# A change to a kernel

A Trainium2 kernel in Tile for eight cores. Each change is traced through the code before it is run; then its result is given, and at the end why.

## The inputs

From the reference program:

~~~python
D_MODEL = 1024
BATCH = 1
SEQ = 256
DEPTH = 2
CHUNK = 64
HEAD_DIM = 64
BLOCK_Q = 128
EPS = 1e-6
A_HEADS = 8
A_KV_HEADS = 2
WINDOW = 128
WINDOW_CHUNKS = WINDOW // CHUNK
B_HEADS = 8
C_HEADS = 8
N_BRANCHES = 3
A_Q = A_HEADS * HEAD_DIM
A_KV = A_KV_HEADS * HEAD_DIM
B_W = B_HEADS * HEAD_DIM
C_W = C_HEADS * HEAD_DIM
IN_SIZES = (A_Q, A_KV, A_KV, B_W, B_W, B_W, B_HEADS, C_W, C_W, C_W, N_BRANCHES * D_MODEL)
IN_COLS = sum(IN_SIZES)
FORGET_OFF = A_Q + 2 * A_KV + 3 * B_W
PEER_HEADS = 8
PEER_NKEYS = 128
PEER_EXPERTS = PEER_NKEYS * PEER_NKEYS
PEER_DKEY = 128
PEER_TOPK = 16
PEER_BLOCK = 128
ADA_PARTS = 6
kernel_name = "chunk_causal_hybrid_gated_mixers_peer"
_drawn_inputs = setup_float32
def setup_float32(seed: int = 0) -> dict:
    key = jax.random.key(0)
    ks = jax.random.split(key, 24)
    f32 = jnp.float32
    D, L = D_MODEL, DEPTH
    def nrm(k, shape, scale):
        return jax.random.normal(k, shape, f32) * scale
    col_scale = jnp.ones((IN_COLS,), f32).at[FORGET_OFF:FORGET_OFF + B_HEADS].set(0.1)
    return {
        'x': nrm(ks[0], (BATCH, SEQ, D), 1.0),
        'c': nrm(ks[1], (BATCH, D), 1.0),
        'w_ada': nrm(ks[2], (L, D, ADA_PARTS * D), 0.5 * D ** -0.5),
        'b_ada': nrm(ks[3], (L, ADA_PARTS * D), 0.02),
        'norm1_g': 1.0 + nrm(ks[4], (L, D), 0.02),
        'w_in': nrm(ks[5], (L, D, IN_COLS), D ** -0.5) * col_scale,
        'b_gate': nrm(ks[6], (L, N_BRANCHES, D), 0.02),
        'q_norm_a': 1.0 + nrm(ks[7], (L, HEAD_DIM), 0.02),
        'k_norm_a': 1.0 + nrm(ks[8], (L, HEAD_DIM), 0.02),
        'sinks': nrm(ks[9], (L, A_HEADS), 0.5),
        'q_norm_b': 1.0 + nrm(ks[10], (L, HEAD_DIM), 0.02),
        'k_norm_b': 1.0 + nrm(ks[11], (L, HEAD_DIM), 0.02),
        'b_forget': 2.0 + 4.0 * jax.random.uniform(ks[12], (L, B_HEADS), f32),
        'w_out_a': nrm(ks[13], (L, A_Q, D), A_Q ** -0.5),
        'w_out_b': nrm(ks[14], (L, B_W, D), B_W ** -0.5),
        'w_out_c': nrm(ks[15], (L, C_W, D), C_W ** -0.5),
        'w_out': nrm(ks[16], (L, D, D), D ** -0.5),
        'norm2_g': 1.0 + nrm(ks[17], (L, D), 0.02),
        'w_query': nrm(ks[18], (L, D, PEER_HEADS * PEER_DKEY), D ** -0.5),
        'q_norm_peer': 1.0 + nrm(ks[19], (L, PEER_DKEY), 0.02),
        'sub_keys_1': nrm(ks[20], (L, PEER_HEADS, PEER_NKEYS, PEER_DKEY // 2), (PEER_DKEY // 2) ** -0.5),
        'sub_keys_2': nrm(ks[21], (L, PEER_HEADS, PEER_NKEYS, PEER_DKEY // 2), (PEER_DKEY // 2) ** -0.5),
        'expert_u': nrm(ks[22], (L, PEER_EXPERTS, D), D ** -0.5),
        'expert_v': nrm(ks[23], (L, PEER_EXPERTS, D), 0.5),
    }
def setup_float32(seed=0):
    import zlib
    import numpy as np
    out = dict(_drawn_inputs(seed))
    spreads = {}
    factors = {'norm1_g': 5.408,
     'b_gate': 8.0,
     'q_norm_a': 8.0,
     'k_norm_a': 8.0,
     'sinks': 7.264,
     'q_norm_b': 8.0,
     'k_norm_b': 8.0,
     'norm2_g': 3.197,
     'q_norm_peer': 3.22}
    for name, (base, spread) in spreads.items():
        noise = np.random.default_rng([zlib.crc32(name.encode()), seed]).standard_normal(out[name].shape)
        drawn = base * np.exp(spread * noise) if base else spread * noise
        out[name] = jnp.asarray(drawn.astype(out[name].dtype))
    for name, factor in factors.items():
        out[name] = (out[name] * factor).astype(out[name].dtype)
    return out
def setup_inputs():
    return {k: jnp.asarray(v).astype(jnp.bfloat16) for k, v in setup_float32(0).items()}
~~~

## The kernel

This version passes the check below. Parts that the changes do not touch are left out, as marked.

~~~python
import numpy as np
import ml_dtypes
from concourse import mybir
import concourse.bass as bass
F32 = mybir.dt.float32
BF = mybir.dt.bfloat16
F16 = mybir.dt.float16
U32 = mybir.dt.uint32
AF = mybir.ActivationFunctionType
OP = mybir.AluOpType
AX = mybir.AxisListType
GROUPS = [list(range(8))]
EPS = 1e-6
D = 1024
OFF_QA, OFF_KA, OFF_VA = 0, 512, 640
OFF_QB, OFF_KB, OFF_VB, OFF_FB = 768, 1280, 1792, 2304
OFF_QC, OFF_KC, OFF_VC, OFF_GL = 2312, 2824, 3336, 3848
NEG = -1e30
def input_shard_spec():
    m8 = ("core_a", "core_b", "hbm")
    return {
        "expert_u": (None, m8, None),
        "expert_v": (None, m8, None),
        "sub_keys_1": (None, m8, None, None),
        "sub_keys_2": (None, m8, None, None),
    }
def _constants():
    bf = ml_dtypes.bfloat16
    q = np.arange(128)
    ab = np.full((8, 128, 384), NEG, np.float32)
# ... lines 31 to 33 left out
        for tb, c0, nk in ((0, 0, 128), (1, 128, 256)):
# ... lines 35 to 49 left out
    iota8 = np.repeat(np.arange(128, dtype=np.float32), 8)[None, :].repeat(128, 0)
    i16 = np.tile(np.arange(16, dtype=np.float32), (128, 1))
    pack = np.concatenate([ident, tri3, triT, cm, bm, i16, -np.ones((128, 128), np.float32)], 1).astype(bf)
    idx7 = np.tile(np.arange(128, dtype=np.uint32), (128, 4))
# ... lines 54 to 56 left out
    pos = np.tile(pos.astype(np.uint32), (128, 2))
    c32 = np.concatenate([ident, triT, -np.ones((128, 128), np.float32)], 1)
    return pack, ab.astype(bf), c32, ident.astype(np.float16), iota8.astype(np.float16), np.concatenate([idx7, pos], 1).astype(np.uint32)
def kernel(tc, ins, outs):
    nc = tc.nc
    out = outs[0]
    V, S, P = nc.vector, nc.scalar, nc.tensor
    pack_np, ab_np, c32_np, id16_np, iota8_np, ints_np = _constants()
    d_pack = nc.inline_tensor(pack_np, name="cpack")
    d_ab = nc.inline_tensor(ab_np, name="cab")
    d_iota8 = nc.inline_tensor(iota8_np, name="ciota")
    d_c32 = nc.inline_tensor(c32_np, name="cc32")
    d_id16 = nc.inline_tensor(id16_np, name="cid16")
    d_ints = nc.inline_tensor(ints_np, name="cints")
    pid = nc.sync.partition_id()
    def ds(a, n):
        return bass.ds(a, n)
    import contextlib
    es = contextlib.ExitStack()
    with es:
        cst = es.enter_context(tc.sbuf_pool(name="cst", bufs=1))
        wts = es.enter_context(tc.sbuf_pool(name="wts", bufs=1))
        sb = es.enter_context(tc.sbuf_pool(name="sb", bufs=1))
        ps = es.enter_context(tc.psum_pool(name="ps", bufs=1))
# ... lines 81 to 84 left out
        def tl(shape, dt, tag, pool=None, bufs=None):
            t = shared.get(tag, tag)
            bufs = nbuf.get(t, bufs)
            kw = {} if bufs is None else {"bufs": bufs}
            return (pool or sb).tile(list(shape), dt, name=tag, tag=t, **kw)
        def pg(shape, dt=F32):
            return ps.tile(list(shape), dt, name="pg", tag="pg", bufs=4)
        def pu(shape, dt=F32):
            return ps.tile(list(shape), dt, name="pu", tag="pu", bufs=2)
        def pv(shape, dt=F32):
            return ps.tile(list(shape), dt, name="pv", tag="pv", bufs=2)
        def mm(o, l, r, start, stop, skip=False):
            P.matmul(o, lhsT=l, rhs=r, start=start, stop=stop, skip_group_check=skip)
        ET = mybir.EngineType
        es.enter_context(tc.manual_schedule(engines={ET.PE, ET.Activation, ET.DVE, ET.SP}))
        def xch(dst, src, **kw):
            with tc.collective(replica_groups=GROUPS, shared_outs=[dst], sems=1) as cc:
                (recv,) = cc.sems
                inc = cc.remote_dma_broadcast_einops(dst, src, remote_sem=recv, **kw)
                cc.wait_inc(recv, inc, acquire=[dst])
        W = [dict(), dict()]
        def load_c(l):
            w = wts.tile([128, 8, 128], BF, name="w_c", tag="w_c")
            src = ins["w_in"][l].rearrange("(k p) c -> p k c", p=128)
            nc.sync.dma_start(out=w[:, :, 0:64], in_=src[:, :, ds(pid * 64 + OFF_QC, 64)])
            nc.sync.dma_start(out=w[:, :, 64:128], in_=src[:, :, ds(pid * 64 + OFF_KC, 64)])
            return w
        def load_nat(l):
            w = wts.tile([128, 8, 449], BF, name="w_nat", tag="w_nat")
            src = ins["w_in"][l].rearrange("(k p) c -> p k c", p=128)
            kvh = nc.sync.snap(pid // 4)
            for c0, off in ((0, pid * 64 + OFF_QA), (64, kvh * 64 + OFF_KA), (128, pid * 64 + OFF_QB), (192, pid * 64 + OFF_KB),
                            (257, kvh * 64 + OFF_VA), (321, pid * 64 + OFF_VB), (385, pid * 64 + OFF_VC)):
                nc.sync.dma_start(out=w[:, :, c0:c0 + 64], in_=src[:, :, ds(off, 64)])
            nc.sync.dma_start(out=w[:, :, 256:257], in_=src[:, :, ds(pid + OFF_FB, 1)], allow_slow_non_contiguous=True)
            return w
        def load_gate(l):
            w = wts.tile([128, 8, 384], BF, name="w_gate", tag="w_gate")
            src = ins["w_in"][l].rearrange("(k p) c -> p k c", p=128)
            for b in range(3):
                nc.sync.dma_start(out=w[:, :, b * 128:(b + 1) * 128], in_=src[:, :, ds(pid * 128 + OFF_GL + b * 1024, 128)])
            return w
        def load_abc(l):
            w = wts.tile([64, 3, 8, 128], BF, name="w_abc", tag="w_abc")
            for b, n in enumerate(("w_out_a", "w_out_b", "w_out_c")):
                nc.sync.dma_start(out=w[:, b], in_=ins[n][l].rearrange("(h p) c -> p h c", p=64)[:, :, ds(pid * 128, 128)])
            return w
        def load_wo(l):
            w = wts.tile([128, 1024], BF, name="w_o", tag="w_o")
            nc.sync.dma_start(out=w[:], in_=ins["w_out"][l][ds(pid * 128, 128), :])
            return w
        def load_wq(l):
            w = wts.tile([128, 8, 128], BF, name="w_q", tag="w_q")
            nc.sync.dma_start(out=w[:], in_=ins["w_query"][l].rearrange("(k p) c -> p k c", p=128)[:, :, ds(pid * 128, 128)])
            kk = wts.tile([128, 2, 64], BF, name="kk", tag="kk")
            nc.sync.dma_start(out=kk[:, 0], in_=ins["sub_keys_1"][l, 0])
            nc.sync.dma_start(out=kk[:, 1], in_=ins["sub_keys_2"][l, 0])
            return w, kk
        bulk = []
        def bulk_dma(**kw):
            i = nc.sync.dma_start(**kw).ins
            if len(bulk) >= 2:
                tc.add_manual_dep(i, bulk[-2].name, mybir.DependencyInfo(mybir.DependencyClass.Sync, mybir.DependencyReason.DATA),
                                  reason="few bulk loads in flight")
            bulk.append(i)
        def load_u(l, i):
            u = wts.tile([128, 4, 1024], BF, name="u_st", tag="u_st", bufs=2)
            for q in range(2):
                e0 = 512 * i + 256 * q
                bulk_dma(out=u[:, 2 * q:2 * q + 2], in_=ins["expert_u"][l, e0:e0 + 256, :].rearrange("(a p) d -> p a d", p=128))
            W[l].setdefault("u", []).append(u)
        def load_v(l, i):
            if i == 0:
                W[l]["v"] = wts.tile([128, 16, 1024], BF, name="v_w", tag="v_w")
            for q in range(2):
                j = 4 * i + 2 * q
                bulk_dma(out=W[l]["v"][:, j:j + 2], in_=ins["expert_v"][l, 128 * j:128 * j + 256, :].rearrange("(a p) d -> p a d", p=128))
# ... lines 162 to 164 left out
        def load_ada(i):
            l, base, per, off = ada_spec[i]
            t = wts.tile([128, 8, 256], BF, name="ada", tag="ada", bufs=2)
            nc.sync.dma_start(out=t[:], in_=wada[l].rearrange("(k p) c -> p k c", p=128)[:, :, ds(pid * per + base + off, 256)])
            adas.append(t)
        S.preload_act_table_set("natural_log_exp_and_others")
        cp = tl([128, pack_np.shape[1]], BF, "cp", cst)
        c32 = tl([128, 384], F32, "c32", cst)
        vr = tl([64, 128], BF, "vr", cst)
# ... lines 174 to 176 left out
        id16 = tl([128, 128], F16, "id16", cst)
# ... lines 178 to 189 left out
        xsn = wts.tile([128, 2, 1024], F32, name="xsn", tag="u_st", bufs=2)
        nc.scalar.dma_start(out=xnat[:], in_=ins["x"][0].rearrange("(b p) d -> p b d", p=128))
        nc.scalar.dma_start(out=c32[:], in_=d_c32[:, :])
        load_ada(0)
        nc.sync.dma_start(out=vr[0:2, :], in_=ins["b_ada"][0][ds(pid * 256, 256)].rearrange("(a b) -> a b", b=128))
        nc.gpsimd.dma_start(out=vr[2:18, :], in_=ins["norm1_g"][:, :].rearrange("l (a b) -> (l a) b", b=128))
        nc.gpsimd.dma_start(out=cp[:, 0:128], in_=d_pack[:, 0:128])
        W[0]["c"] = load_c(0)
        W[0]["nat"] = load_nat(0)
        nc.sync.dma_start(out=cp[:, 128:], in_=d_pack[:, 128:])
        nc.gpsimd.dma_start(out=vr[18:34, :], in_=ins["norm2_g"][:, :].rearrange("l (a b) -> (l a) b", b=128))
        nc.gpsimd.dma_start(out=vr[40:42, :], in_=ins["q_norm_peer"][:, :])
        for i, n in enumerate(("q_norm_a", "k_norm_a", "q_norm_b", "k_norm_b")):
            nc.gpsimd.dma_start(out=vr[42 + 2 * i:44 + 2 * i, 0:64], in_=ins[n][:, :])
        ab = tl([128, 384], BF, "ab", cst)
        nc.sync.dma_start(out=ab[:], in_=d_ab[ds(pid, 1), :, :].rearrange("o p k -> p (o k)"))
        xown = tl([32, 1024], BF, "xown", cst)
        nc.sync.dma_start(out=xown[:], in_=ins["x"][0][ds(pid * 32, 32), :])
        for l in range(2):
            nc.sync.dma_start(out=vr[34 + 3 * l:37 + 3 * l, :], in_=ins["b_gate"][l][:, ds(pid * 128, 128)])
        nc.sync.dma_start(out=vr[50:54, :], in_=ins["b_ada"][0][ds(pid * 512 + 2048, 512)].rearrange("(a b) -> a b", b=128))
        nc.sync.dma_start(out=vr[54:60, :], in_=ins["b_ada"][1][ds(pid * 768, 768)].rearrange("(a b) -> a b", b=128))
        snk = tl([128, 2, 2], BF, "snk", cst)
        for l in range(2):
            nc.sync.dma_start(out=snk[:, l, 0:1], in_=ins["sinks"][l:l + 1, ds(pid, 1)].partition_broadcast(128))
            nc.sync.dma_start(out=snk[:, l, 1:2], in_=ins["b_forget"][l:l + 1, ds(pid, 1)].partition_broadcast(128))
        nc.sync.dma_start(out=id16[:], in_=d_id16[:, :])
        W[0]["gate"] = load_gate(0)
        def warm(n):
            wp = ps.tile([128, 512], F32, name="pu", tag="pu", bufs=2)
            for _ in range(n):
                mm(wp[:], wrm[:, 0:128], wrm[:], True, True)
        warm(16)
        ones_r = tl([128, 128], BF, "ones_r", cst)
        V.memset(ones_r[:], 1.0 / 1024.0)
# ... lines 225 to 237 left out
        def flush():
            while pend:
                pend.pop(0)()
        def fill(n=1):
            for _ in range(n):
                flush()
                if fillers:
                    fillers.pop(0)()
        def add_u_fillers(l, uT, idx):
            for i in idx:
                for a in range(4):
                    def f(i=i, a=a):
                        u = W[l]["u"][i]
                        pt = pu([128, 8, 128], BF)
                        for k in range(8):
                            P.transpose(pt[:, k], u[:, a, k * 128:(k + 1) * 128], ident)
                        e0 = (4 * i + a) * 128
                        def ev():
                            nev[0] += 1
                            (V.tensor_copy if nev[0] % 2 and not act_only[0] else S.copy)(uT[:, :, e0:e0 + 128], pt[:])
                        pend.append(ev)
                    fillers.append(f)
# ... lines 260 to 270 left out
        for b in range(2):
            S.activation(junk[:], xnat[:, b], AF.Square, accum_out=ss0[:, b:b + 1])
            S.activation(r0[:, b:b + 1], ss0[:, b:b + 1], AF.Ln, scale=1.0 / D, bias=eps_t[:])
            S.activation(r0[:, b:b + 1], r0[:, b:b + 1], AF.Exp, scale=-0.5)
            V.tensor_scalar(xsn[:, b], xnat[:, b], r0[:, b:b + 1], None, OP.mult)
        pts = []
        for kq in range(4):
            pt = pg([128, 2, 256])
            for k in range(2):
                for b in range(2):
                    P.transpose(pt[:, k, b * 128:(b + 1) * 128], xsn[:, b, (kq * 2 + k) * 128:(kq * 2 + k + 1) * 128], id32)
            pts.append(pt)
        load_ada(1)
        load_u(0, 0)
        W[0]["abc"] = load_abc(0)
        W[0]["wo"] = load_wo(0)
        load_ada(2)
        load_u(0, 1)
        W[0]["wq"], W[0]["kk"] = load_wq(0)
        ints = tl([128, ints_np.shape[1]], U32, "ints", cst)
        nc.sync.dma_start(out=ints[:], in_=d_ints[:, :])
        iota8 = tl([128, 128, 8], F16, "iota8", cst)
        nc.sync.dma_start(out=iota8[:], in_=d_iota8[:, :].rearrange("p (i t) -> p i t", t=8))
        load_ada(3)
        load_ada(4)
        vt_p = pv([128, 64], BF)
        P.transpose(vt_p[:, 0:18], vr[0:18, :], cp[0:18, 0:18])
        vt0 = tl([128, 18], F32, "vt0", cst)
        V.tensor_copy(vt0[:], vt_p[:, 0:18])
        def matvec(i, bias, dst):
            w = adas[i]
            p = pv([128, 2, 2])
            for j in range(2):
                for k in range(8):
                    mm(p[:, j], w[:, k, j * 128:(j + 1) * 128], sil[:, k], k == 0, k == 7)
            V.tensor_tensor(dst, p[:, :, 0], bias, OP.add)
            V.tensor_tensor(dst, p[:, :, 1], dst, OP.add)
        modA_s = tl([128, 2], F32, "modA_s", cst)
        matvec(0, vt0[:, 0:2], modA_s[:])
        modA = tl([128, 8, 2], F32, "modA", cst)
        xch(modA[:], modA_s[:], repeat="R p f -> S p R f")
        mA = modA[:].rearrange("p r j -> p (r j)")
        n1g = vt0[:, 2:18].rearrange("p (l k) -> p l k", l=2)
        mods = [dict(), dict()]
        a1 = tl([128, 8], F32, "a1_0", cst)
        V.scalar_tensor_tensor(a1[:], mA[:, 8:16], 1.0, n1g[:, 0], OP.add, OP.mult)
        mods[0]["a1"], mods[0]["sh1"] = a1[:], mA[:, 0:8]
        hT0 = tl([128, 8, 256], F16, "hTm")
        hT0lo = tl([128, 8, 256], F16, "hTlo")
        for kt in range(8):
            h32 = tl([128, 256], F32, "h32", bufs=2)
            S.activation(h32[:], pts[kt // 2][:, kt % 2, :], AF.Identity, scale=mods[0]["a1"][:, kt:kt + 1], bias=mods[0]["sh1"][:, kt:kt + 1])
            V.tensor_copy(hT0[:, kt, :], h32[:])
            V.tensor_tensor(hT0lo[:, kt, :], h32[:], hT0[:, kt, :], OP.subtract)
        vt = tl([128, 60], F32, "vt", cst)
        n2g = vt[:, 18:34].rearrange("p (l k) -> p l k", l=2)
        nbg = tl([128, 6], F32, "nbg", cst)
        qnp = vt[:, 40:42]
        gqk = tl([64, 2, 4], F32, "gqk", cst)
        snf = tl([128, 2, 2], F32, "snf", cst)
        nsn = tl([128, 2, 2], F32, "nsn", cst)
        xT = tl([128, 8, 32], F32, "xT", cst)
        def small_vectors():
            vt_p2 = pg([128, 64], BF)
            P.transpose(vt_p2[:, 0:60], vr[0:60, :], cp[0:60, 0:60])
            px = pg([128, 8, 32], BF)
            for k in range(8):
                P.transpose(px[:, k], xown[:, k * 128:(k + 1) * 128], cp[0:32, 0:32])
            V.tensor_copy(vt[:], vt_p2[:, 0:60])
            V.tensor_scalar(nbg[:], vt[:, 34:40], -1.0, None, OP.mult)
            for i in range(4):
                V.tensor_scalar(gqk[:, :, i], vt[0:64, 42 + 2 * i:44 + 2 * i], 0.125 if i % 2 == 0 else 1.0, None, OP.mult)
            V.tensor_copy(snf[:], snk[:])
            V.tensor_scalar(nsn[:], snk[:], -1.0, None, OP.mult)
            V.tensor_copy(xT[:], px[:])
        mp0_s = tl([128, 4], F32, "mp0_s", cst)
        mp1_s = tl([128, 6], F32, "mp1_s", cst)
        mp0 = tl([128, 8, 4], F32, "mp0", cst)
        mp1 = tl([128, 8, 6], F32, "mp1", cst)
        def mods0():
            m0 = tl([128, 32], F32, "m0", cst)
            V.tensor_copy(m0[:].rearrange("p (r j) -> p r j", j=4), mp0[:])
            mods[0].update(g1=m0[:, 0:8], sh2=m0[:, 8:16], sc2=m0[:, 16:24], g2=m0[:, 24:32])
            a = tl([128, 8], F32, "a2_0", cst)
            V.scalar_tensor_tensor(a[:], mods[0]["sc2"], 1.0, n2g[:, 0], OP.add, OP.mult)
            mods[0]["a2"] = a[:]
        def mods1():
            m1 = tl([128, 48], F32, "m1", cst)
            V.tensor_copy(m1[:].rearrange("p (r j) -> p r j", j=6), mp1[:])
            mods[1].update(sh1=m1[:, 0:8], sc1=m1[:, 8:16], g1=m1[:, 16:24], sh2=m1[:, 24:32], sc2=m1[:, 32:40], g2=m1[:, 40:48])
            for n, sc_, gg in (("a1", "sc1", n1g[:, 1]), ("a2", "sc2", n2g[:, 1])):
                a = tl([128, 8], F32, n + "_1", cst)
                V.scalar_tensor_tensor(a[:], mods[1][sc_], 1.0, gg, OP.add, OP.mult)
                mods[1][n] = a[:]
        def bc_t(v, n=32):
            return v.unsqueeze(2).broadcast_to([128, 8, n])
        def norm_own(a, sh):
            sq = tl([128, 8, 32], BF, "sq")
            S.activation(sq[:], xT[:], AF.Square)
            xa = tl([128, 8, 32], F32, "xa")
            V.tensor_tensor(xa[:], xT[:], bc_t(a), OP.mult)
            p = pg([128, 32])
            for k in range(8):
                mm(p[:], ones_r[:], sq[:, k], k == 0, k == 7)
            rs = tl([128, 32], F32, "rs")
            S.activation(rs[:], p[:], AF.Ln, bias=eps_t[:])
            S.activation(rs[:], rs[:], AF.Exp, scale=-0.5)
            V.tensor_tensor(xa[:], xa[:], rs[:].unsqueeze(1).broadcast_to([128, 8, 32]), OP.mult)
            ho = tl([128, 8, 32], F16, "ho")
            V.tensor_tensor(ho[:], xa[:], bc_t(sh), OP.add)
            return ho
        def gather_h(ho):
            hT = tl([128, 8, 8, 32], F16, "hT")
            xch(hT[:].rearrange("p r k t -> p r (k t)"), ho[:].rearrange("p k t -> p (k t)"), repeat="R p f -> S p R f")
            return hT
        def keys(l):
            pk = pg([128, 128], BF)
            P.transpose(pk[:], W[l]["kk"][:].rearrange("p a d -> p (a d)"), ident)
            V.tensor_copy(bds[l][0:64, 0:128], pk[0:64, :])
            V.tensor_copy(bds[l][64:128, 128:256], pk[64:128, :])
        def mixers(l, hr, extra):
            w = W[l]
            HT = F32 if l == 0 else F16
            idh = id32 if l == 0 else id16
            pc = pv([128, 256])
            if l == 0:
                nat = [pu([128, 449]) for b in range(2)]
                for k in range(8):
                    for i, h_ in enumerate((hT0, hT0lo)):
                        mm(pc[:], w["c"][:, k, :], h_[:, k, :], k + i == 0, k == 7 and i == 1, True)
                        n = 449 if i == 0 else 257
                        for b in range(2):
                            mm(nat[b][:, 0:n], h_[:, k, 128 * b:128 * b + 128], w["nat"][:, k, 0:n], k + i == 0, k == 7 and i == 1, True)
                hg = lambda k: hT0[:, k, :]
                small_vectors()
                early0()
            else:
                hT = tl([128, 8, 256], F16, "hTm")
                for q in range(2):
                    V.tensor_copy(hT[:, :, q * 128:(q + 1) * 128].rearrange("p k (r t) -> p r k t", t=32), hr[:, 4 * q:4 * q + 4])
                for k in range(8):
                    mm(pc[:], w["c"][:, k, :], hr[:, :, k, :], k == 0, k == 7)
                nat = [pg([128, 449]) for b in range(2)]
                for k in range(8):
                    mm(nat[0][:], hT[:, k, 0:128], w["nat"][:, k, :], k == 0, k == 7)
                hg = lambda k: hT[:, k, :]
            qkc = tl([64, 2, 256], HT, "qkc")
            S.activation(qkc[:, 0], pc[0:64, :], AF.Copy, scale=8.0 ** -0.5)
            V.tensor_scalar(qkc[:, 1], pc[64:128, :], 8.0 ** -0.5, None, OP.mult)
            pz = pv([128, 384])
            mm(pz[:], ident, cmask, True, False, True)
            mm(pz[:, 0:256], qkc[:, 1, 0:128], qkc[:, 0, :], False, False, True)
            mm(pz[:, 256:384], qkc[:, 1, 128:256], qkc[:, 0, 128:256], False, False, True)
            if l == 1:
                for k in range(8):
                    mm(nat[1][:], hT[:, k, 128:256], w["nat"][:, k, :], k == 0, k == 7)
            az = tl([128, 384], F32, "az")
            sq = tl([128, 2, 256], F32, "sqn")
            ss = tl([128, 2, 4], F32, "ssn")
# ... lines 430 to 432 left out
            def norm_b(b):
                S.activation(sq[:, b], nat[b][:, 0:256], AF.Square)
                V.tensor_reduce(ss[:, b], sq[:, b].rearrange("p (g d) -> p g d", d=64), AX.X, OP.add)
                V.tensor_scalar(fx[:, b:b + 1], nat[b][:, 256:257], snf[:, l, 1:2], None, OP.add)
                S.activation(rs[:, b], ss[:, b], AF.Ln, scale=1.0 / 64, bias=eps_t[:])
                S.activation(rs[:, b], rs[:, b], AF.Exp, scale=-0.5)
                V.tensor_tensor(qk[:, b], nat[b][:, 0:256].rearrange("p (g d) -> p g d", d=64),
                                rs[:, b].unsqueeze(2).broadcast_to([128, 4, 64]), OP.mult)
# ... lines 441 to 457 left out
            for i2 in (1, 0):
# ... lines 459 to 462 left out
                pqs[i2] = pq
            tr_, no_ = (tri32, no32) if l == 0 else (triT, nones)
            mm(pz[:, 0:256], tr_, lr[:, 0:256], False, False, True)
            mm(pz[:, 128:256], no_, lr[:, 256:384], False, False, True)
            mm(pz[:, 256:384], tr_, lr[:, 256:384], False, True, True)
            aT = tl([128, 384], F16, "aT")
            S.activation(aT[:], pz[:], AF.Exp)
            nx = tl([128, 2], F32, "nx")
            V.tensor_scalar(nx[:], fx[:], -1.0, 0.0, OP.mult, OP.max)
            V.tensor_tensor(nx[:], nx[:], fa[:], OP.add)
            hi = tl([128, 2], F16, "lfhi")
            V.tensor_copy(hi[:], nx[:])
# ... lines 475 to 484 left out
            def gate_mm(b):
                p = pv([128, 256])
                for k in range(8):
                    mm(p[:], w["gate"][:, k, b * 128:(b + 1) * 128], hg(k), k == 0, k == 7)
                return p
            def gate_act(b, p):
                S.activation(gt[:, b], p[:], AF.Exp, scale=-1.0, bias=nbg[:, 3 * l + b:3 * l + b + 1])
                S.activation(gt[:, b], gt[:, b], AF.Ln, bias=one_t[:])
                S.activation(gt[:, b], gt[:, b], AF.Exp, scale=-1.0)
            ys = [tl([64, 256], F16, "ys%d" % b) for b in range(3)]
            yd = [tl([64, 8, 256], F16, "yd%d" % b) for b in range(3)]
            def pv_mul(b, aT_):
                py = pg([64, 256])
                mm(py[:], vv[:, 0, b * 64:(b + 1) * 64], aT_[:, 0:256], True, False)
                mm(py[:, 128:256], vv[:, 1, b * 64:(b + 1) * 64], aT_[:, 256:384], False, True)
                return py
            py = pv_mul(2, aT)
            gp = [None] * 3
            pSs, nms, pes, dens, pTs = {}, {}, {}, {}, {}
            for b in (1, 0):
# ... lines 505 to 513 left out
                mm(pS[:, 0:128], q[:, 0:128], kx[:, 0:128], False, False, True)
                mm(pS[:, 128:384], q[:, 128:256], kx[:, 0:256], False, True, True)
                pSs[b] = pS
            gp[2] = gate_mm(2)
            gp[1] = gate_mm(1)
            V.tensor_copy(ys[2][:], py[:])
            xch(yd[2][:], ys[2][:], repeat="R p f -> S p R f")
            for b in (1, 0):
                nm = tl([128, 2], F32, "nm%d" % b)
                V.tensor_reduce(nm[:, 0:1], pSs[b][:, 0:128], AX.X, OP.max, negate=True)
                V.tensor_reduce(nm[:, 1:2], pSs[b][:, 128:384], AX.X, OP.max, negate=True)
                if b == 0:
# ... lines 526 to 535 left out
            for b in (1, 0):
# ... lines 537 to 548 left out
                V.tensor_copy(ys[b][:], py[:])
                xch(yd[b][:], ys[b][:], repeat="R p f -> S p R f")
                if b == 1:
                    fill()
                    gate_act(2, gp[2])
                    gp[0] = gate_mm(0)
                else:
                    gate_act(1, gp[1])
                    gate_act(0, gp[0])
            extra()
            fill()
            mg = tl([128, 256], F16, "mg")
            acc = tl([128, 256], F32, "mgacc")
            tmp = tl([128, 256], F32, "mgtmp")
            for n, b in enumerate((2, 1, 0)):
                p = pg([128, 256])
                for r in range(8):
                    mm(p[:], w["abc"][:, b, r], yd[b][:, r], r == 0, r == 7)
                V.tensor_tensor(acc[:] if n == 0 else tmp[:], p[:], gt[:, b], OP.mult)
                if n:
                    V.tensor_tensor(mg[:] if n == 2 else acc[:], acc[:], tmp[:], OP.add)
                if n < 2:
                    fill(1)
            flush()
            wos = tl([128, 8, 8, 32], F16, "wos")
            for d2 in range(4):
                p = pg([128, 2, 256])
                for i in range(2):
                    dt = 2 * d2 + i
# ... lines 578 to 588 left out
            return po
        def resid(po, g):
            t = tl([128, 8, 32], F32, "rt")
            V.tensor_tensor(t[:], po[:], bc_t(g), OP.mult)
            V.tensor_tensor(xT[:], xT[:], t[:], OP.add)
        def peer(l, hT, uT, mid, fin):
# ... lines 595 to 599 left out
            def u_mm(j2):
                p = pu([128, 2, 256])
                for j in range(2):
                    e0 = (2 * j2 + j) * 128
                    for k in range(8):
                        mm(p[:, j], uT[:, k, e0:e0 + 128], hk(k), k == 0, k == 7)
                up.append(p)
            def u_act(j2):
                S.activation(act[j2 // 4][:, 2 * (j2 % 4):2 * (j2 % 4) + 2].rearrange("p j r t -> p j (r t)"), up[j2][:], AF.Gelu_apprx_tanh)
# ... lines 609 to 657 left out
            T = tl([128, 2, 16], F32, "T16")
# ... lines 659 to 665 left out
            G_ = nc.gpsimd
# ... lines 667 to 702 left out
            u_mm(7)
            u_act(6)
            u_act(7)
            mid()
            act_only[0] = True
            fill(2)
            flush()
            act_only[0] = False
# ... lines 711 to 735 left out
            def reduce_half(h):
                p = pg([128, 8, 16])
                for r in range(8):
                    mm(p[:].rearrange("p k t -> p (k t)"), ident, pod[h][:, r], r == 0, r == 7)
                t = tl([128, 8, 16], F32, "rt2")
                V.tensor_tensor(t[:], p[:], bc_t(g2, 16), OP.mult)
                V.tensor_tensor(xT[:, :, 16 * h:16 * h + 16], xT[:, :, 16 * h:16 * h + 16], t[:], OP.add)
                fin(h)
            for h in range(2):
                pos = tl([128, 8, 8, 16], F16, "pos%d" % h)
                for dq in range(2):
                    p = pv([128, 4, 128])
                    for j in range(16):
                        for dt in range(4):
                            d0 = (4 * dq + dt) * 128
                            mm(p[:, dt], w["v"][:, j, d0:d0 + 128], act[j // 8][:, j % 8, :, 16 * h:16 * h + 16], j == 0 and dt == 0, j == 15, True)
                    (V.tensor_copy if dq == 0 else S.copy)(pos[:, :, 4 * dq:4 * dq + 4, :].rearrange("p s k t -> p k s t"), p[:].rearrange("p k (s t) -> p k s t", t=16))
                    if h == 1 and dq == 0:
                        reduce_half(0)
                xch(pod[h][:], pos[:].rearrange("p s k t -> p s (k t)"), rearrange="R p S f -> S p R f")
            reduce_half(1)
        ias = tl([128, 16, 16], F16, "ias", cst)
        V.tensor_copy(ias[:], i16.unsqueeze(2).broadcast_to([128, 16, 16]))
        uTs = [None, None]
        def new_uT(l, idx):
            if uTs[l] is None:
                uTs[l] = wts.tile([128, 8, 2048], BF, name="uT", tag="uT")
            add_u_fillers(l, uTs[l], idx)
        new_uT(0, range(4))
        def extra0():
            keys(0)
        def early0():
            matvec(1, vt[:, 50:52], mp0_s[:, 0:2])
            matvec(2, vt[:, 52:54], mp0_s[:, 2:4])
            xch(mp0[:], mp0_s[:], repeat="R p f -> S p R f")
        for i in range(2):
            load_u(0, 2 + i)
        load_ada(5)
        for i in range(4):
            load_v(0, i)
        po = mixers(0, None, extra0)
        mods0()
        resid(po, mods[0]["g1"])
        ho = norm_own(mods[0]["a2"], mods[0]["sh2"])
        h2T = gather_h(ho)
# ... lines 781 to 788 left out
        W[1]["gate"] = load_gate(1)
        W[1]["abc"] = load_abc(1)
        W[1]["wo"] = load_wo(1)
        def mid0():
            for i in range(3):
                matvec(3 + i, vt[:, 54 + 2 * i:56 + 2 * i], mp1_s[:, 2 * i:2 * i + 2])
            xch(mp1[:], mp1_s[:], repeat="R p f -> S p R f")
        peer(0, h2T, uTs[0], mid0, lambda h: None)
        W[1]["wq"], W[1]["kk"] = load_wq(1)
        for i in range(4):
            load_v(1, i)
        S.preload_act_table_set("natural_log_exp_and_others")
        mods1()
        ho = norm_own(mods[1]["a1"], mods[1]["sh1"])
        hr = gather_h(ho)
        fill(2)
        def extra1():
            keys(1)
            for i in range(2):
                load_u(1, 2 + i)
        po = mixers(1, hr, extra1)
        resid(po, mods[1]["g1"])
        ho = norm_own(mods[1]["a2"], mods[1]["sh2"])
        h2T = gather_h(ho)
# ... lines 813 to 816 left out
        def fin1(h):
            if not xall:
                xall.append(wts.tile([16, 2, 8, 1024], BF, name="xall", tag="uT"))
            xb = tl([128, 8, 16], BF, "xb%d" % h)
            V.tensor_copy(xb[:], xT[:, :, 16 * h:16 * h + 16])
            pt = pg([16, 8, 128], BF)
            for k in range(8):
                P.transpose(pt[:, k], xb[:, k], ident)
            xo = tl([16, 1024], BF, "xo%d" % h)
            V.tensor_copy(xo[:], pt[:].rearrange("p k d -> p (k d)"))
            xch(xall[0][:, h], xo[:], repeat="R p f -> S p R f")
# ... lines 828 to 832 left out
~~~

## The check

Each version is built for the chip and then run in the instruction-level simulator with its race detector on. The run must end, and the outputs must be finite and agree with the reference within bounds. A version can fail by a data race, a semaphore race, a deadlock, NaN or inf, wrong values, a read of memory that it has not written, or a refusal by the build. The simulator fills memory that was never written with NaN and refuses most reads of bytes that still belong to an earlier tile. Tile gives a tile its slot at its first write; tiles of one tag take their slots in the order in which the code first writes them, while other ready work may be reordered; a deadlock over slots is found when the kernel is built.

## Change 1, to the kernel above

~~~diff
--- before.py
+++ after.py
@@ -113,10 +113,15 @@
             w = wts.tile([128, 8, 449], BF, name="w_nat", tag="w_nat")
             src = ins["w_in"][l].rearrange("(k p) c -> p k c", p=128)
             kvh = nc.sync.snap(pid // 4)
-            for c0, off in ((0, pid * 64 + OFF_QA), (64, kvh * 64 + OFF_KA), (128, pid * 64 + OFF_QB), (192, pid * 64 + OFF_KB),
-                            (257, kvh * 64 + OFF_VA), (321, pid * 64 + OFF_VB), (385, pid * 64 + OFF_VC)):
-                nc.sync.dma_start(out=w[:, :, c0:c0 + 64], in_=src[:, :, ds(off, 64)])
+            def part(lst):
+                for c0, off in lst:
+                    nc.sync.dma_start(out=w[:, :, c0:c0 + 64], in_=src[:, :, ds(off, 64)])
+            part(((0, pid * 64 + OFF_QA), (64, kvh * 64 + OFF_KA), (128, pid * 64 + OFF_QB), (192, pid * 64 + OFF_KB)))
             nc.sync.dma_start(out=w[:, :, 256:257], in_=src[:, :, ds(pid + OFF_FB, 1)], allow_slow_non_contiguous=True)
+            vals = lambda: part(((257, kvh * 64 + OFF_VA), (321, pid * 64 + OFF_VB), (385, pid * 64 + OFF_VC)))
+            if l == 0:
+                return w, vals
+            vals()
             return w
         def load_gate(l):
             w = wts.tile([128, 8, 384], BF, name="w_gate", tag="w_gate")
@@ -195,26 +200,11 @@
         nc.gpsimd.dma_start(out=vr[2:18, :], in_=ins["norm1_g"][:, :].rearrange("l (a b) -> (l a) b", b=128))
         nc.gpsimd.dma_start(out=cp[:, 0:128], in_=d_pack[:, 0:128])
         W[0]["c"] = load_c(0)
-        W[0]["nat"] = load_nat(0)
-        nc.sync.dma_start(out=cp[:, 128:], in_=d_pack[:, 128:])
+        W[0]["nat"], nat_vals = load_nat(0)
         nc.gpsimd.dma_start(out=vr[18:34, :], in_=ins["norm2_g"][:, :].rearrange("l (a b) -> (l a) b", b=128))
         nc.gpsimd.dma_start(out=vr[40:42, :], in_=ins["q_norm_peer"][:, :])
         for i, n in enumerate(("q_norm_a", "k_norm_a", "q_norm_b", "k_norm_b")):
             nc.gpsimd.dma_start(out=vr[42 + 2 * i:44 + 2 * i, 0:64], in_=ins[n][:, :])
-        ab = tl([128, 384], BF, "ab", cst)
-        nc.sync.dma_start(out=ab[:], in_=d_ab[ds(pid, 1), :, :].rearrange("o p k -> p (o k)"))
-        xown = tl([32, 1024], BF, "xown", cst)
-        nc.sync.dma_start(out=xown[:], in_=ins["x"][0][ds(pid * 32, 32), :])
-        for l in range(2):
-            nc.sync.dma_start(out=vr[34 + 3 * l:37 + 3 * l, :], in_=ins["b_gate"][l][:, ds(pid * 128, 128)])
-        nc.sync.dma_start(out=vr[50:54, :], in_=ins["b_ada"][0][ds(pid * 512 + 2048, 512)].rearrange("(a b) -> a b", b=128))
-        nc.sync.dma_start(out=vr[54:60, :], in_=ins["b_ada"][1][ds(pid * 768, 768)].rearrange("(a b) -> a b", b=128))
-        snk = tl([128, 2, 2], BF, "snk", cst)
-        for l in range(2):
-            nc.sync.dma_start(out=snk[:, l, 0:1], in_=ins["sinks"][l:l + 1, ds(pid, 1)].partition_broadcast(128))
-            nc.sync.dma_start(out=snk[:, l, 1:2], in_=ins["b_forget"][l:l + 1, ds(pid, 1)].partition_broadcast(128))
-        nc.sync.dma_start(out=id16[:], in_=d_id16[:, :])
-        W[0]["gate"] = load_gate(0)
         def warm(n):
             wp = ps.tile([128, 512], F32, name="pu", tag="pu", bufs=2)
             for _ in range(n):
@@ -280,33 +270,45 @@
                 for b in range(2):
                     P.transpose(pt[:, k, b * 128:(b + 1) * 128], xsn[:, b, (kq * 2 + k) * 128:(kq * 2 + k + 1) * 128], id32)
             pts.append(pt)
-        load_ada(1)
-        load_u(0, 0)
-        W[0]["abc"] = load_abc(0)
-        W[0]["wo"] = load_wo(0)
-        load_ada(2)
-        load_u(0, 1)
-        W[0]["wq"], W[0]["kk"] = load_wq(0)
-        ints = tl([128, ints_np.shape[1]], U32, "ints", cst)
-        nc.sync.dma_start(out=ints[:], in_=d_ints[:, :])
-        iota8 = tl([128, 128, 8], F16, "iota8", cst)
-        nc.sync.dma_start(out=iota8[:], in_=d_iota8[:, :].rearrange("p (i t) -> p i t", t=8))
-        load_ada(3)
-        load_ada(4)
         vt_p = pv([128, 64], BF)
         P.transpose(vt_p[:, 0:18], vr[0:18, :], cp[0:18, 0:18])
         vt0 = tl([128, 18], F32, "vt0", cst)
         V.tensor_copy(vt0[:], vt_p[:, 0:18])
         def matvec(i, bias, dst):
             w = adas[i]
-            p = pv([128, 2, 2])
+            p = pu([128, 2, 2])
             for j in range(2):
                 for k in range(8):
                     mm(p[:, j], w[:, k, j * 128:(j + 1) * 128], sil[:, k], k == 0, k == 7)
             V.tensor_tensor(dst, p[:, :, 0], bias, OP.add)
-            V.tensor_tensor(dst, p[:, :, 1], dst, OP.add)
+            return V.tensor_tensor(dst, p[:, :, 1], dst, OP.add)
         modA_s = tl([128, 2], F32, "modA_s", cst)
-        matvec(0, vt0[:, 0:2], modA_s[:])
+        mod_ready = matvec(0, vt0[:, 0:2], modA_s[:]).ins
+        warm(6)
+        def after(i, dep):
+            tc.add_manual_dep(i, dep.name, mybir.DependencyInfo(mybir.DependencyClass.Sync, mybir.DependencyReason.DATA), reason="exchange first")
+        after(nc.sync.dma_start(out=cp[:, 128:], in_=d_pack[:, 128:]).ins, mod_ready)
+        nat_vals()
+        ab = tl([128, 384], BF, "ab", cst)
+        nc.sync.dma_start(out=ab[:], in_=d_ab[ds(pid, 1), :, :].rearrange("o p k -> p (o k)"))
+        xown = tl([32, 1024], BF, "xown", cst)
+        nc.sync.dma_start(out=xown[:], in_=ins["x"][0][ds(pid * 32, 32), :])
+        for l in range(2):
+            nc.sync.dma_start(out=vr[34 + 3 * l:37 + 3 * l, :], in_=ins["b_gate"][l][:, ds(pid * 128, 128)])
+        nc.sync.dma_start(out=vr[50:54, :], in_=ins["b_ada"][0][ds(pid * 512 + 2048, 512)].rearrange("(a b) -> a b", b=128))
+        nc.sync.dma_start(out=vr[54:60, :], in_=ins["b_ada"][1][ds(pid * 768, 768)].rearrange("(a b) -> a b", b=128))
+        snk = tl([128, 2, 2], BF, "snk", cst)
+        for l in range(2):
+            nc.sync.dma_start(out=snk[:, l, 0:1], in_=ins["sinks"][l:l + 1, ds(pid, 1)].partition_broadcast(128))
+            nc.sync.dma_start(out=snk[:, l, 1:2], in_=ins["b_forget"][l:l + 1, ds(pid, 1)].partition_broadcast(128))
+        nc.sync.dma_start(out=id16[:], in_=d_id16[:, :])
+        load_u(0, 0)
+        load_u(0, 1)
+        load_ada(1)
+        W[0]["gate"] = load_gate(0)
+        load_ada(2)
+        W[0]["abc"] = load_abc(0)
+        W[0]["wo"] = load_wo(0)
         modA = tl([128, 8, 2], F32, "modA", cst)
         xch(modA[:], modA_s[:], repeat="R p f -> S p R f")
         mA = modA[:].rearrange("p r j -> p (r j)")
@@ -318,10 +320,10 @@
         hT0 = tl([128, 8, 256], F16, "hTm")
         hT0lo = tl([128, 8, 256], F16, "hTlo")
         for kt in range(8):
-            h32 = tl([128, 256], F32, "h32", bufs=2)
+            h32 = tl([128, 256], F32, "h32", bufs=3)
             S.activation(h32[:], pts[kt // 2][:, kt % 2, :], AF.Identity, scale=mods[0]["a1"][:, kt:kt + 1], bias=mods[0]["sh1"][:, kt:kt + 1])
             V.tensor_copy(hT0[:, kt, :], h32[:])
-            V.tensor_tensor(hT0lo[:, kt, :], h32[:], hT0[:, kt, :], OP.subtract)
+            (nc.gpsimd if kt % 2 else V).tensor_tensor(hT0lo[:, kt, :], h32[:], hT0[:, kt, :], OP.subtract)
         vt = tl([128, 60], F32, "vt", cst)
         n2g = vt[:, 18:34].rearrange("p (l k) -> p l k", l=2)
         nbg = tl([128, 6], F32, "nbg", cst)
@@ -388,7 +390,7 @@
             P.transpose(pk[:], W[l]["kk"][:].rearrange("p a d -> p (a d)"), ident)
             V.tensor_copy(bds[l][0:64, 0:128], pk[0:64, :])
             V.tensor_copy(bds[l][64:128, 128:256], pk[64:128, :])
-        def mixers(l, hr, extra):
+        def mixers(l, hr, extra, early):
             w = W[l]
             HT = F32 if l == 0 else F16
             idh = id32 if l == 0 else id16
@@ -398,12 +400,9 @@
                 for k in range(8):
                     for i, h_ in enumerate((hT0, hT0lo)):
                         mm(pc[:], w["c"][:, k, :], h_[:, k, :], k + i == 0, k == 7 and i == 1, True)
-                        n = 449 if i == 0 else 257
                         for b in range(2):
-                            mm(nat[b][:, 0:n], h_[:, k, 128 * b:128 * b + 128], w["nat"][:, k, 0:n], k + i == 0, k == 7 and i == 1, True)
+                            mm(nat[b][:, 0:257], h_[:, k, 128 * b:128 * b + 128], w["nat"][:, k, 0:257], k + i == 0, k == 7 and i == 1, True)
                 hg = lambda k: hT0[:, k, :]
-                small_vectors()
-                early0()
             else:
                 hT = tl([128, 8, 256], F16, "hTm")
                 for q in range(2):
@@ -412,7 +411,7 @@
                     mm(pc[:], w["c"][:, k, :], hr[:, :, k, :], k == 0, k == 7)
                 nat = [pg([128, 449]) for b in range(2)]
                 for k in range(8):
-                    mm(nat[0][:], hT[:, k, 0:128], w["nat"][:, k, :], k == 0, k == 7)
+                    mm(nat[0][:, 0:257], hT[:, k, 0:128], w["nat"][:, k, 0:257], k == 0, k == 7, True)
                 hg = lambda k: hT[:, k, :]
             qkc = tl([64, 2, 256], HT, "qkc")
             S.activation(qkc[:, 0], pc[0:64, :], AF.Copy, scale=8.0 ** -0.5)
@@ -421,9 +420,16 @@
             mm(pz[:], ident, cmask, True, False, True)
             mm(pz[:, 0:256], qkc[:, 1, 0:128], qkc[:, 0, :], False, False, True)
             mm(pz[:, 256:384], qkc[:, 1, 128:256], qkc[:, 0, 128:256], False, False, True)
-            if l == 1:
+            if l == 0:
+                small_vectors()
+            else:
                 for k in range(8):
-                    mm(nat[1][:], hT[:, k, 128:256], w["nat"][:, k, :], k == 0, k == 7)
+                    mm(nat[1][:, 0:257], hT[:, k, 128:256], w["nat"][:, k, 0:257], k == 0, k == 7, True)
+            hn = hT0 if l == 0 else hT
+            for b in range(2):
+                for k in range(8):
+                    mm(nat[b][:, 257:449], hn[:, k, 128 * b:128 * b + 128], w["nat"][:, k, 257:449], False, k == 7, True)
+            fill(2)
             az = tl([128, 384], F32, "az")
             sq = tl([128, 2, 256], F32, "sqn")
             ss = tl([128, 2, 4], F32, "ssn")
@@ -465,6 +471,7 @@
             mm(pz[:, 0:256], tr_, lr[:, 0:256], False, False, True)
             mm(pz[:, 128:256], no_, lr[:, 256:384], False, False, True)
             mm(pz[:, 256:384], tr_, lr[:, 256:384], False, True, True)
+            fill()
             aT = tl([128, 384], F16, "aT")
             S.activation(aT[:], pz[:], AF.Exp)
             nx = tl([128, 2], F32, "nx")
@@ -498,6 +505,16 @@
                 mm(py[:], vv[:, 0, b * 64:(b + 1) * 64], aT_[:, 0:256], True, False)
                 mm(py[:, 128:256], vv[:, 1, b * 64:(b + 1) * 64], aT_[:, 256:384], False, True)
                 return py
+            mg = tl([128, 256], F16, "mg")
+            acc = tl([128, 256], F32, "mgacc")
+            tmp = tl([128, 256], F32, "mgtmp")
+            def out_proj(n, b):
+                p = pg([128, 256])
+                for r in range(8):
+                    mm(p[:], w["abc"][:, b, r], yd[b][:, r], r == 0, r == 7)
+                V.tensor_tensor(acc[:] if n == 0 else tmp[:], p[:], gt[:, b], OP.mult)
+                if n:
+                    V.tensor_tensor(mg[:] if n == 2 else acc[:], acc[:], tmp[:], OP.add)
             py = pv_mul(2, aT)
             gp = [None] * 3
             pSs, nms, pes, dens, pTs = {}, {}, {}, {}, {}
@@ -516,6 +533,8 @@
                 pSs[b] = pS
             gp[2] = gate_mm(2)
             gp[1] = gate_mm(1)
+            early()
+            fill()
             V.tensor_copy(ys[2][:], py[:])
             xch(yd[2][:], ys[2][:], repeat="R p f -> S p R f")
             for b in (1, 0):
@@ -549,27 +568,18 @@
                 V.tensor_copy(ys[b][:], py[:])
                 xch(yd[b][:], ys[b][:], repeat="R p f -> S p R f")
                 if b == 1:
-                    fill()
                     gate_act(2, gp[2])
                     gp[0] = gate_mm(0)
+                    out_proj(0, 2)
+                    fill()
                 else:
                     gate_act(1, gp[1])
+                    out_proj(1, 1)
                     gate_act(0, gp[0])
             extra()
-            fill()
-            mg = tl([128, 256], F16, "mg")
-            acc = tl([128, 256], F32, "mgacc")
-            tmp = tl([128, 256], F32, "mgtmp")
-            for n, b in enumerate((2, 1, 0)):
-                p = pg([128, 256])
-                for r in range(8):
-                    mm(p[:], w["abc"][:, b, r], yd[b][:, r], r == 0, r == 7)
-                V.tensor_tensor(acc[:] if n == 0 else tmp[:], p[:], gt[:, b], OP.mult)
-                if n:
-                    V.tensor_tensor(mg[:] if n == 2 else acc[:], acc[:], tmp[:], OP.add)
-                if n < 2:
-                    fill(1)
+            fill(2)
             flush()
+            out_proj(2, 0)
             wos = tl([128, 8, 8, 32], F16, "wos")
             for d2 in range(4):
                 p = pg([128, 2, 256])
@@ -703,7 +713,6 @@
             u_mm(7)
             u_act(6)
             u_act(7)
-            mid()
             act_only[0] = True
             fill(2)
             flush()
@@ -751,6 +760,7 @@
                             mm(p[:, dt], w["v"][:, j, d0:d0 + 128], act[j // 8][:, j % 8, :, 16 * h:16 * h + 16], j == 0 and dt == 0, j == 15, True)
                     (V.tensor_copy if dq == 0 else S.copy)(pos[:, :, 4 * dq:4 * dq + 4, :].rearrange("p s k t -> p k s t"), p[:].rearrange("p k (s t) -> p k s t", t=16))
                     if h == 1 and dq == 0:
+                        mid()
                         reduce_half(0)
                 xch(pod[h][:], pos[:].rearrange("p s k t -> p s (k t)"), rearrange="R p S f -> S p R f")
             reduce_half(1)
@@ -762,18 +772,27 @@
                 uTs[l] = wts.tile([128, 8, 2048], BF, name="uT", tag="uT")
             add_u_fillers(l, uTs[l], idx)
         new_uT(0, range(4))
-        def extra0():
-            keys(0)
         def early0():
             matvec(1, vt[:, 50:52], mp0_s[:, 0:2])
             matvec(2, vt[:, 52:54], mp0_s[:, 2:4])
             xch(mp0[:], mp0_s[:], repeat="R p f -> S p R f")
-        for i in range(2):
-            load_u(0, 2 + i)
-        load_ada(5)
+        def extra0():
+            keys(0)
+            matvec(3, vt[:, 54:56], mp1_s[:, 0:2])
+            matvec(4, vt[:, 56:58], mp1_s[:, 2:4])
+        W[0]["wq"], W[0]["kk"] = load_wq(0)
+        ints = tl([128, ints_np.shape[1]], U32, "ints", cst)
+        nc.sync.dma_start(out=ints[:], in_=d_ints[:, :])
+        iota8 = tl([128, 128, 8], F16, "iota8", cst)
+        nc.sync.dma_start(out=iota8[:], in_=d_iota8[:, :].rearrange("p (i t) -> p i t", t=8))
+        load_u(0, 2)
+        load_ada(3)
+        load_ada(4)
+        load_u(0, 3)
         for i in range(4):
             load_v(0, i)
-        po = mixers(0, None, extra0)
+        load_ada(5)
+        po = mixers(0, None, extra0, early0)
         mods0()
         resid(po, mods[0]["g1"])
         ho = norm_own(mods[0]["a2"], mods[0]["sh2"])
@@ -790,13 +809,14 @@
         W[1]["abc"] = load_abc(1)
         W[1]["wo"] = load_wo(1)
         def mid0():
-            for i in range(3):
-                matvec(3 + i, vt[:, 54 + 2 * i:56 + 2 * i], mp1_s[:, 2 * i:2 * i + 2])
+            matvec(5, vt[:, 58:60], mp1_s[:, 4:6])
             xch(mp1[:], mp1_s[:], repeat="R p f -> S p R f")
         peer(0, h2T, uTs[0], mid0, lambda h: None)
         W[1]["wq"], W[1]["kk"] = load_wq(1)
         for i in range(4):
             load_v(1, i)
+        for i in range(2):
+            load_u(1, 2 + i)
         S.preload_act_table_set("natural_log_exp_and_others")
         mods1()
         ho = norm_own(mods[1]["a1"], mods[1]["sh1"])
@@ -804,9 +824,7 @@
         fill(2)
         def extra1():
             keys(1)
-            for i in range(2):
-                load_u(1, 2 + i)
-        po = mixers(1, hr, extra1)
+        po = mixers(1, hr, extra1, lambda: None)
         resid(po, mods[1]["g1"])
         ho = norm_own(mods[1]["a2"], mods[1]["sh2"])
         h2T = gather_h(ho)
~~~

### Trace

1. The diff, in its order.
- `load_nat`: seven column loads split into four plus the forget column, then three value loads (columns 257–448), deferred through `nat_vals` for l = 0.
- Constant and bias loads, `id16` and the gate weights move after `matvec(0)`; `cp[:, 128:]` gains an edge on `mod_ready`. The `ada`, `u_st`, `w_abc` and `w_o` loads change place on SP.
- `matvec` takes PSUM tag `pu` instead of `pv` and returns its last instruction; `warm(6)` is added on `pu`.
- `h32` goes from 2 to 3 slots; odd `hT0lo` subtractions go to GpSimd.
- `nat` matmuls split into columns 0:257 and 257:449. `small_vectors` moves, `early` becomes a parameter, `fill(2)` comes before `az`, and another `fill()` after the `pz` group.
- `out_proj` replaces the merge loop, with fills shifted.
- `mid()` moves into h = 1; matvecs 3 and 4 move into `extra0`. Late loads of layers 0 and 1 are reordered.

2. GpSimd subtraction. Operands are `h32` (F32), `hT0` and `hT0lo` (F16). All three come from SBUF pools, and the Trainium skill bars GpSimd from PSUM. Three `h32` slots of 1 KiB each add 1 KiB per partition. Tile tracks the SBUF dependencies across engines, so the PE read of `hT0lo` waits for it.

3. The split `nat` accumulation. The first matmul, `nat[b][:, 0:257]` with `start` at k + i = 0, clears the written bits of its bank over the quadrants written. For b = 0 and 1 these are separate tiles and so separate banks. Later, `mm(nat[b][:, 257:449], ..., False, k == 7, True)` finds clear bits at k = 0 and overwrites, then adds for k = 1..7. The page on PSUM describes exactly this: a group without a first flag over disjoint columns overwrites where bits are clear. Values: 192 columns from `hn`, matching 257:449. For l = 0, `hT0` alone supplies values, as the old n = 257 for `hT0lo` did. This closes.

4. Early SP order. `after(cp[:, 128:] load, mod_ready)` waits on a DVE add. That add needs `matvec(0)`, thus `adas[0]`, `vt0` and `sil`; `vt0` needs `vr[0:18]` and `cp[0:18, 0:18]`, all issued earlier (the first columns of `cp` on the GpSimd queue). The instructions that make `sil` are left out. `load_u(0,0)` takes the second `u_st` slot, and `load_u(0,1)` takes the slot of `xsn`, whose transposes are already issued on PE. `load_ada(2)` reuses the slot of `adas[0]`, already read by `matvec(0)`. No wait here points forward.

5. Later SP order. `load_u(0,2)` needs the slot of u 0, read by fillers 0–3. Then `load_ada(3)` needs `matvec(1)`, and `load_ada(4)` needs `matvec(2)`, both in `early0`. `matvec(3)` in `extra0` needs `load_ada(3)`. Filler count before `extra0`, from the printed fills alone: `fill(2)` gives two, the one after `pz` one more, the one after `early()` one more, and b = 1 one more, so at least fillers 0 to 4. So u 0 would be free before `matvec(3)`, if those fillers can run. The names are also present, because `W[0]["u"]` has four entries before `mixers(0)`.

6. PSUM tag `pu` in layer 0. Its `bufs=2` is written directly in `pu`, so the hidden `nbuf` does not alter it. Tiles in code order: `warm(16)`, `matvec(0)`, `warm(6)`, then `nat = [pu([128, 449]) for b in range(2)]`. The warm tiles have no reader and `matvec(0)` is read by DVE at once, so `nat[0]` and `nat[1]` get both slots. They hold them until their last reads. Those reads include `norm_b`: `S.activation(sq[:, b], nat[b][:, 0:256], AF.Square)`, the `fx` add on `nat[b][:, 256:257]`, and the `qk` product on DVE. `norm_b` is defined after `az`, and therefore called after it.

7. Can the new `fill(2)` run there? It stands before `az`, so before every call of `norm_b`. `new_uT(0, range(4))` has queued 16 fillers. By hand:
- First trip: `flush()` finds `pend` empty; f0 asks `pt = pu([128, 8, 128], BF)` and issues eight transposes into it. This tile needs a slot, and the older one belongs to `nat[0]`. The transposes wait for all accesses of `nat[0]`, including `V.tensor_scalar(fx[:, b:b + 1], nat[b][:, 256:257], ...)`.
- Second trip: `flush()` emits the pending copy of f0 at once. `nev[0]` becomes 1, provided it starts even; the other parity selects `S.copy`. `act_only` is presumably False here, though its initial value is among the left-out lines.
- f1 then asks for the slot of `nat[1]`.

8. Does the wait close into a circle? `tc.manual_schedule(engines={ET.PE, ET.Activation, ET.DVE, ET.SP})` names DVE and ACT, so their streams keep the code's order. If the copy is on DVE, the DVE stream has the copy of pt0 before `norm_b`'s `fx` add. The copy waits for f0's transposes on PE; these wait for the slot of `nat[0]`; that slot waits for the `fx` add, which stands behind the copy on DVE. If the copy is on ACT, it stands before the `Square` that also reads `nat[0]`, and the same circle forms. The parity and the initial `act_only` therefore do not matter. Nothing earlier reads `nat`: the printed code between is `qkc`, `pz`, `small_vectors` and the value matmuls. A second circle needs no copy: PE itself holds f0 ahead of later `pz` work, but that alone would resolve through other engines. The copy is what closes it.

9. Was the earlier code free of this? Its first visible fill in `mixers` came in the b = 1 branch, after `norm_b` and the reads of `qk`, so `nat` had been read by then. Its `early0` matvecs, issued while `nat` held `pu`, used `pv`. The new `matvec` on `pu` is issued later, after `gate_mm(1)`, and would meet free slots by itself.

10. Layer 1. There `nat` uses `pg`, four slots, so `fill(2)` with `pu` has no such conflict. `load_u(1,2)` and `load_u(1,3)` precede the mixers and follow `load_v(1)` on SP; their slots depend on layer-1 fillers whose queueing is left out, so this stays open but cannot matter before layer 0.

11. `out_proj` and gates. Before `out_proj(0, 2)`, `gate_act(2)` writes `gt[:, 2]`; before `out_proj(1, 1)`, `gate_act(1)` writes `gt[:, 1]`; before `out_proj(2, 0)`, `gate_act(0)` does. `acc` is written at n = 0 and read at n = 1. `pv` holds the two gate tiles, and `gp[0]` comes after `gate_act(2)` frees one. `mid()` in peer reads `ada` 5 through `pu`; `mp1` is used only in `mods1()` afterwards. No value fault shows.

12. Weighing. One finding stands: in layer 0, `fill(2)` asks for a third `pu` tile while both slots hold `nat`, and its pending copy is placed ahead of the reads of `nat` on an engine whose order is fixed. It occurs on every schedule that keeps these engines in code order and is met while slots are assigned, before any numbers exist. The forecast is a slot deadlock, found at the build.

Verdict before the run: it deadlocks (chance of passing: 6 in 100).

### Result

The version deadlocked.

~~~text
concourse.bass_interp.DeadlockException: Deadlock detected!
Tile pu_460 (needed by I-461, InstMatmult from kernel.py::243) is waiting for a slot of tag 'pu' (without tag= or offset=, a tile's tag is its name) of pool 'ps' (bufs=2); all of that tag's slots are held by pu_367, pu_368.
Tile u_st_345 (needed by I-346, InstDMACopy from kernel.py::150) is waiting for a slot of tag 'u_st' (without tag= or offset=, a tile's tag is its name) of pool 'wts' (bufs=2); all of that tag's slots are held by u_st_261, u_st_264.
If the tiles on a line above must be live at the same time, raise bufs= for their tag or give some of them another tag.
Core 0, ins I-347, InstDMACopy from kernel.py::150 deadlocked waiting for instruction I-346, InstDMACopy from kernel.py::150 to start in instruction I-347
Core 0, ins I-349, InstDMACopy from kernel.py::173 deadlocked waiting for instruction I-347, InstDMACopy from kernel.py::150 to start in instruction I-349
Core 0, ins I-351, InstDMACopy from kernel.py::173 deadlocked waiting for instruction I-349, InstDMACopy from kernel.py::173 to start in instruction I-351
Core 0, ins I-353, InstDMACopy from kernel.py::150 deadlocked waiting for instruction I-346, InstDMACopy from kernel.py::150 to complete in instruction I-353
Core 0, ins I-353, InstDMACopy from kernel.py::150 deadlocked waiting for instruction I-351, InstDMACopy from kernel.py::173 to start in instruction I-353
Core 0, ins I-356, InstDMACopy from kernel.py::150 deadlocked waiting for instruction I-354, InstDMACopy from kernels/t
~~~

## Trying a fix

Steps 6 to 8 found it: pu_460 is filler 0's tile, pu_367 and pu_368 are layer 0's `nat`; u_st_345 is `load_u(0, 2)`, starved behind it. `early0` and `extra0` also call `matvec` on `pu` while a filler's copy is still pending.

~~~diff
--- before.py
+++ after.py
@@ -277,4 +277,5 @@
         def matvec(i, bias, dst):
             w = adas[i]
+            flush()
             p = pu([128, 2, 2])
             for j in range(2):
@@ -430,5 +431,6 @@
                 for k in range(8):
                     mm(nat[b][:, 257:449], hn[:, k, 128 * b:128 * b + 128], w["nat"][:, k, 257:449], False, k == 7, True)
-            fill(2)
+            if l == 1:
+                fill(2)
             az = tl([128, 384], F32, "az")
             sq = tl([128, 2, 256], F32, "sqn")
@@ -472,5 +474,6 @@
             mm(pz[:, 128:256], no_, lr[:, 256:384], False, False, True)
             mm(pz[:, 256:384], tr_, lr[:, 256:384], False, True, True)
-            fill()
+            if l == 1:
+                fill()
             aT = tl([128, 384], F16, "aT")
             S.activation(aT[:], pz[:], AF.Exp)
@@ -517,4 +520,6 @@
                     V.tensor_tensor(mg[:] if n == 2 else acc[:], acc[:], tmp[:], OP.add)
             py = pv_mul(2, aT)
+            if l == 0:
+                fill(3)
             gp = [None] * 3
             pSs, nms, pes, dens, pTs = {}, {}, {}, {}, {}
~~~

Layer 0 now runs its three fillers after `pv_mul` has consumed `vv`, so both `nat` tiles have likely had their last reads. `flush()` in `matvec` places a pending copy ahead of the adds. Fillers 0 to 4 still precede `extra0`, enough for `load_u(0, 2)` and then `load_ada(3)`. The risk is a left-out `pu` user, or a second fault among the moved loads and collectives that this deadlock hid; a pass is more likely than not. Chance of passing: 77 in 100.

The patched version passed the check.

The pass confirms that the slot deadlock is gone, in the simulator only; the patched version was not run on a chip. The patch cures the fault. Layer 0 gives up its filler work at the two places before `pv_mul`; layer 1 keeps it. No run tested the `flush()` in `matvec` alone, so its need is unproven; it also rests on left-out lines holding no flush. That `nat` has been read by then is likewise a guess at left-out lines.

## Why change 1 failed

The rule comes from the message: a tile waits for a slot of its tag. Here the wait becomes a circle because the evacuation that follows the new tile stands, on an engine in fixed code order, ahead of the last reads of the tile that holds the slot.

Before the change `nat` was held in `pu` too, but the first printed fill in `mixers` came in the b == 1 branch, after `norm_b`, and `early0` drew from `pv`.

On a chip. The build stops while the instructions are being ordered, so no program exists and nothing reaches a chip.

The trace in hindsight. The forecast was right, by the right cause; steps 6 to 8 decided it, and they hold. Step 5 gives its filler count only "if those fillers can run", which steps 7 and 8 then deny. Step 8's "second circle" is no circle but a wait, which by its own next words would resolve.

Step 9 says that the moved `matvec` "would meet free slots by itself". That looks only at `nat`: the filler after the `pz` group leaves its copy pending, and its tile still holds one of the two slots when `early0` runs, unless a left-out line flushes first. The deadlock at `fill(2)` comes first, so the verdict does not rest on this.

Step 4 left `sil` to left-out lines, and step 7 the starting `nev` and `act_only`; step 8 shows that the last two do not matter to the verdict. The order of `norm_b`'s calls is also left out, though its definition after `fill(2)` bounds it. The slots that step 10 left open for layer 1 are settled only by the passing run of the patched version.

To carry over. When filler work that allocates from a tag is moved earlier, list which tiles hold that tag's slots at the new place and whether their last reads come later on an engine in fixed order, behind the filler's own evacuation, or need work that stands behind the filler's writes on their engine. When other work is moved to that tag, check also that tiles whose evacuation is still pending do not hold all of that tag's slots where it takes one.
